# A change to a kernel

A Trainium2 kernel in raw Bass. Each change is traced through the code before it is run; then its result is given, and at the end why.

## The inputs

From the reference program:

~~~python
D_MODEL = 1024
BATCH = 1
SEQ = 256
DEPTH = 2
ATTN_HEADS = 8
HEAD_DIM = 64
ATTN_WIDTH = ATTN_HEADS * HEAD_DIM
CONV_GROUPS = 8
CONV_WIDTH = D_MODEL - ATTN_WIDTH
CONV_KERNEL = 31
MIX_IN = 3 * ATTN_WIDTH + 2 * CONV_WIDTH
ROPE_THETA = 10000.0
MOBA_BLOCK = 256
MOBA_TOPK = 3
MOBA_Q_CHUNK = 32
PEER_HEADS = 8
PEER_NKEYS = 128
PEER_EXPERTS = PEER_NKEYS * PEER_NKEYS
PEER_QDIM = 256
PEER_HALF = PEER_QDIM // 2
PEER_TOPK = 16
PEER_TOK_CHUNK = 128
DEEPNORM_ALPHA = (2 * DEPTH) ** 0.25
DEEPNORM_BETA = (8 * DEPTH) ** -0.25
LN_EPS = 1e-5
kernel_name = "hymba_moba_conformer_peer_deepnorm"
_drawn_inputs = setup_inputs
def setup_inputs(seed: int = 0) -> dict:
    key = jax.random.key(seed)
    ks = jax.random.split(key, 16)
    f32 = jnp.float32
    x = jax.random.normal(ks[0], (BATCH, SEQ, D_MODEL), f32)
    col_scale = jnp.concatenate([
        jnp.ones((2 * ATTN_WIDTH,), f32),
        jnp.full((ATTN_WIDTH,), DEEPNORM_BETA, f32),
        jnp.ones((2 * CONV_WIDTH,), f32)])
    w_in = jax.random.normal(ks[1], (DEPTH, D_MODEL, MIX_IN), f32) * D_MODEL ** -0.5 * col_scale
    conv_w = jax.random.normal(ks[2], (DEPTH, CONV_KERNEL, CONV_WIDTH), f32) * CONV_KERNEL ** -0.5
    conv_b = 0.01 * jax.random.normal(ks[3], (DEPTH, CONV_WIDTH), f32)
    conv_ln_g = 1.0 + 0.01 * jax.random.normal(ks[4], (DEPTH, CONV_WIDTH), f32)
    conv_ln_b = 0.01 * jax.random.normal(ks[5], (DEPTH, CONV_WIDTH), f32)
    w_out = jax.random.normal(ks[6], (DEPTH, D_MODEL, D_MODEL), f32) * D_MODEL ** -0.5 * DEEPNORM_BETA
    ln1_g = 1.0 + 0.01 * jax.random.normal(ks[7], (DEPTH, D_MODEL), f32)
    ln1_b = 0.01 * jax.random.normal(ks[8], (DEPTH, D_MODEL), f32)
    peer_wq = jax.random.normal(ks[9], (DEPTH, D_MODEL, PEER_HEADS * PEER_QDIM), f32) * D_MODEL ** -0.5
    peer_keys = jax.random.normal(ks[10], (DEPTH, PEER_HEADS, 2, PEER_NKEYS, PEER_HALF), f32) * PEER_HALF ** -0.5
    peer_u = jax.random.normal(ks[11], (DEPTH, PEER_EXPERTS, D_MODEL), f32) * D_MODEL ** -0.5
    peer_v = jax.random.normal(ks[12], (DEPTH, PEER_EXPERTS, D_MODEL), f32) * DEEPNORM_BETA
    ln2_g = 1.0 + 0.01 * jax.random.normal(ks[13], (DEPTH, D_MODEL), f32)
    ln2_b = 0.01 * jax.random.normal(ks[14], (DEPTH, D_MODEL), f32)
    return {"x": x, "w_in": w_in, "conv_w": conv_w, "conv_b": conv_b,
            "conv_ln_g": conv_ln_g, "conv_ln_b": conv_ln_b, "w_out": w_out,
            "ln1_g": ln1_g, "ln1_b": ln1_b, "peer_wq": peer_wq, "peer_keys": peer_keys,
            "peer_u": peer_u, "peer_v": peer_v, "ln2_g": ln2_g, "ln2_b": ln2_b}
def setup_inputs(seed=0):
    import zlib
    import numpy as np
    out = dict(_drawn_inputs(seed))
    spreads = {}
    factors = {'conv_b': 2.841, 'conv_ln_g': 3.419, 'conv_ln_b': 3.476}
    for name, (base, spread) in spreads.items():
        noise = np.random.default_rng([zlib.crc32(name.encode()), seed]).standard_normal(out[name].shape)
        drawn = base * np.exp(spread * noise) if base else spread * noise
        out[name] = __import__('jax').numpy.asarray(drawn.astype(out[name].dtype))
    for name, factor in factors.items():
        out[name] = (out[name] * factor).astype(out[name].dtype)
    return out
~~~

## The kernel

This version passes the check below. Parts that the changes do not touch are left out, as marked.

~~~python
from contextlib import ExitStack
import numpy as np
import concourse.bass as bass
from concourse import mybir
P = 128
SEQ, D, DEPTH = 256, 1024, 2
HEADS, DH = 8, 64
AW = HEADS * DH
CW = D - AW
TAPS = 31
PH, NK, TOPK = 8, 128, 16
HC = 2 * PH
ALPHA = (2 * DEPTH) ** 0.25
# ... lines 14 to 17 left out
TT = SEQ // P
KC = D // P
CT = CW // P
PAIRS = HEADS // 2
HALF = D // 2
AG0 = 0
QKV0 = AG0 + 2 * CT
WO0 = QKV0 + 3 * (KC // 2)
WQ0 = WO0 + KC
U0 = WQ0 + HC
V0 = U0 + NK
TILES = V0 + NK
RING = 4
HALF_TILES = U0 + NK - WQ0
UNITS = HALF_TILES // 2
RAW_RING, UNIT_SLOTS, UNIT_SEMS = 8, 8, 4
EARLY = 4
QP_BANKS = 3
BOUND_UNIT = 2.0 ** -26
LEAST = 2.0 ** -100
EXPONENT = 0x7F800000
LN_REACH = float(D) ** 0.5
HI_LEAD, LO_LEAD = 3, 2
WHI_LEAD, WLO_LEAD = 2, 1
GROUP = 8
GROUPS = SEQ // GROUP
GROUP_TILES = NK // 2 // GROUPS
TURN_GROUPS = RING // GROUP_TILES
TABLE_BLOCKS = 6
SHIFTS, SHIFTED = 4, 3
STRIP = P // SHIFTS
# ... lines 49 to 54 left out
PER_CHUNK = TAPS + 3
# ... lines 56 to 58 left out
PROBS_RING = 4
TURNS = NK // RING
LAST = TURNS - 1
TOP_GROUPS = 4
# ... lines 63 to 65 left out
PAIR_HEADS = 2
EXP_TURN, CHOSEN_TURN = 11, 13
G_TURN = TURNS // 2
A_RESTS = ((1, 1, 1, 1), (1, 1, 1, 0)) * 4
# ... lines 70 to 75 stand in the diff
WIDE, NARROW = 4, 4
WIDE_SUMS = WIDE * TOPK
SUMS = WIDE_SUMS + (TOPK - WIDE) * NARROW
assert (WIDE + 1) * (NARROW + 1) > TOPK
# ... lines 80 to 84 left out
        self.one = (self.sem, unit)
# ... lines 86 to 102 left out
    def ended(self, turn, turns=1):
        assert turn.n == turn.per_turn, (turn.n, turn.per_turn)
        self.n += turns * turn.n
def build(nc, x_in, stream, keys_t, conv_p, ln_p, rope, causal, x1_dram, out):
    f32, f32r, u32, bf16, f16 = (mybir.dt.float32, mybir.dt.float32r, mybir.dt.uint32,
                                 mybir.dt.bfloat16, mybir.dt.float16)
    ALU, ACT = mybir.AluOpType, mybir.ActivationFunctionType
    X = mybir.AxisListType.X
    ds = bass.ds
    ctx = ExitStack()
    with ctx:
        start = (nc.sbuf_base + 31) // 32 * 32
        used = [start]
        def place(name, shape, dt=f32, at=None):
            size = int(np.prod(shape[1:])) * (2 if dt in (bf16, f16) else 4)
            if at is None:
                at = used[0]
                used[0] += size
            return nc.alloc_sbuf_tensor_at(name, shape, dt, offset=at)
        raw = place("raw", [P, RING, D])
# ... lines 123 to 126 left out
        half_w = place("half_tiles", [P, RING, 2, D], f16, at=lo_at)
# ... lines 128 to 135 left out
        ident = place("ident", [P, P])
        iota = place("iota", [P, P])
        key_block = place("key_blocks", [P, 5, SEG], f16)
# ... lines 139 to 149 stand in the diff
        xt_at = used[0]
        xt = place("xt", [P, KC, 2, SEQ], f32r)
# ... lines 152 to 157 stand in the diff
        act = used[0]
        h = place("h", [P, NK * SEQ])
        assert used[0] <= nc.sbuf_top, used[0]
# ... lines 161 to 163 left out
        def inside(name, at, shape, dt=f32):
            assert at + int(np.prod(shape[1:])) * 4 <= NK * SEQ * 4
            return place(name, shape, dt, at=act + at)
# ... lines 167 to 189 left out
        spread = [inside(f"spread_taps{n}", at, [P, SHIFTS, TAP_STEPS[n], STRIP])
                  for n, at in enumerate((79872, 95232, 99328))]
        mixed = inside("mixed", 104320, [P, KC, 2, SEQ], f32r)
# ... lines 193 to 198 stand in the diff
        s_sb = inside("scores", s_at, [P, TT * HC * NK])
        t0 = s_at + TT * HC * NK * 4
        top_iu = inside("top_index_u", t0 + 2048, [P, TT, HC, TOPK], u32)
# ... lines 202 to 226 left out
        ln_sum, ln_mean, ln_squares = piece(2 * TT), piece(TT), piece(TT)
# ... lines 228 to 230 left out
        bank = [ctx.enter_context(nc.psum_tensor(f"bank{n}", [P, 512], f32)) for n in range(8)]
        acc_banks = bank[0:4]
        ring_banks = bank[4:8]
        ag_banks = [bank[2 * c:2 * c + 2] for c in range(CT)]
        conv_banks = {1: bank[5], 2: bank[7], 3: bank[6]}
        pt_bank, pv_bank = bank[4], bank[5]
        sums_bank, total_bank = bank[6], bank[7]
# ... lines 238 to 244 stand in the diff
        squared, summed_ps = signal("unit_squared", UNITS), signal("unit_sum_ps", UNITS)
        bound_made = signal("unit_bound_made", UNITS)
        unit_made, back_made = signal("unit_made", UNITS), signal("unit_back_made", UNITS)
# ... lines 248 to 250 left out
        hi_done = signal("hi_done", TILES)
        lo_done = [signal(f"lo_done{j}", TILES // RING) for j in range(RING)]
        tile_used = signal("tile_used", TILES, primed=RING)
# ... lines 254 to 284 left out
        x1_kept, x1_back = signal("x1_in_dram", TT, 16), signal("x1_back", TT, 16)
# ... lines 286 to 299 left out
        g_ps, w_done = signal("gate_matrix_ps", 2 * GROUPS), signal("w_done", 2 * GROUPS, primed=2)
        whi_done, wlo_done = signal("w_hi_done", NK), signal("w_lo_done", NK)
# ... lines 302 to 307 left out
        def whole_number(column):
            return column.bitcast(mybir.dt.int32)
        def raw_of(f):
            return early_raw[:, f, :] if f < EARLY else raw_8[:, (f - EARLY) % RAW_RING, :]
# ... lines 312 to 317 stand in the diff
            return early_in[q] if 2 * q < EARLY else unit_in[(q - EARLY // 2) % UNIT_SEMS]
        def unit_loaded(layer, q):
            before = 0 if 2 * q < EARLY else (q - EARLY // 2) // UNIT_SEMS
# ... lines 321 to 323 left out
        def _(sp):
            def load(turn, rows, j):
                sp.wait_ge(*lo_done[j](0, turn))
                sp.dma_start(raw[:, j, :], stream[ds((RING * rows + j) * P, P), :])\
                  .then_inc(*raw_in[j].one)
# ... lines 329 to 333 left out
            turns = TILES // RING
            attn, conv = WO0 // RING, WO0 // RING + 1
            for layer in range(DEPTH):
# ... lines 337 to 354 left out
                for f in range(HALF_TILES):
                    n = WQ0 + f
                    if f == 0:
                        sp.wait_ge(*normed(layer, CT))
                        sp.wait_ge(*qk_ps(layer, 4))
                    elif EARLY <= f < EARLY + RING:
                        before = n - 2 * RING
                        sp.wait_ge(*lo_done[before % RING](layer, before // RING + 1))
                    elif EARLY + RING <= f < EARLY + RAW_RING:
                        sp.wait_ge(*tile_used(layer, n - 3 * RING + 1))
                    elif f >= EARLY + RAW_RING:
                        before = n - RAW_RING
# ... lines 367 to 375 stand in the diff
                    sp.wait_ge(*x_ready(DEPTH - 1, 2 * t + c + 1))
                    sp.dma_start(out[t * P:(t + 1) * P, cols], x[:, t, cols])\
                      .then_inc(*out_done.one)
            sp.wait_ge(*out_done(0, 2 * TT))
        @block.gpsimd
        def _(pool):
# ... lines 382 to 399 left out
              .then_inc(*strips_summed.one)
            pool.wait_ge(*strips_summed(0, 2))
            nc.gpsimd.tensor_tensor(strip_sum[:, :], strip_part[:, :], diagonal(3), ALU.add)\
# ... lines 403 to 408 stand in the diff
                nc.gpsimd.tensor_scalar(x_peak[:, 3:4], x_peak[:, 2:3], LEAST, None, ALU.max)\
                  .then_inc(*x_unit.one)
                pool.wait_ge(*x_power(layer, 1))
# ... lines 412 to 414 left out
                nc.gpsimd.tensor_scalar(x_peak[:, 6:7], x_peak[:, 4:5], 2.0 ** -15, None,
                                        ALU.mult).then_inc(*x_unit.one)
                pool.wait_ge(*x_unit(layer, 4))
                nc.gpsimd.tensor_scalar(x_peak[:, 7:8], whole_number(x_peak[:, 6:7]),
                                        float(-63 << 23), None, ALU.add).then_inc(*x_unit.one)
                pool.wait_ge(*x_unit(layer, 5))
                for q in range(UNITS):
                    slot = slice(q % UNIT_SLOTS, q % UNIT_SLOTS + 1)
                    pool.wait_ge(*bound_made(layer, q + 1))
                    nc.gpsimd.tensor_scalar(whole_number(to_half[:, slot]),
                                            whole_number(bound[:, slot]), -1.0, float(191 << 23),
                                            ALU.mult, ALU.add).then_inc(*unit_made.one)
# ... lines 427 to 449 stand in the diff
                def slot_of(f):
                    return slice(f // 2 % UNIT_SLOTS, f // 2 % UNIT_SLOTS + 1)
                def half_head(f):
                    n = WQ0 + f
                    act.wait_ge(*unit_made(layer, f // 2 + 1))
                    act.wait_ge(*tile_used(layer, n - RING + 1))
                    nc.scalar.activation(half_w[:, n % RING, 0, :], raw_of(f), ACT.Copy,
                                         scale=to_half[:, slot_of(f)]).then_inc(*hi_done.one)
                def square(q):
# ... lines 459 to 461 left out
                    nc.scalar.activation(unread[:, :, :], raw_unit(q), ACT.Square,
                                         accum_out=squares[:, q % 2:q % 2 + 1])\
# ... lines 464 to 700 left out
                def w_head(i, j):
                    i, j = i + j // RING, j % RING
                    act.wait_ge(*tile_used(layer, RING * i + (V0 + j - RING + 1)))
                    nc.scalar.activation(ws[:, j, 0, :], h[:, ds(i * (RING * SEQ) + j * SEQ, SEQ)],
                                         ACT.Copy).then_inc(*whi_done.one)
                def first_w_heads():
                    act.wait_ge(*w_done(layer, GROUPS))
                    act.wait_ge(*squared(layer, UNITS))
                    for b in range(WHI_LEAD):
                        nc.scalar.activation(ws[:, b, 0, :], h[:, b * SEQ:(b + 1) * SEQ],
                                             ACT.Copy).then_inc(*whi_done.one)
                u_turn(LAST, before_last=first_w_heads)
                def v_turn(i):
# ... lines 714 to 726 stand in the diff
                act.wait_ge(*wlo_done(layer, SEG))
                act.wait_ge(*g_ps(layer, 2 * GROUPS))
                act.dma_start(ln2_g[:, :], ln_p[ds(layer * 4 + 2, 1), :].to_broadcast([P, D]))\
# ... lines 730 to 746 stand in the diff
        def _(dve):
            vec = nc.vector
            dve.wait_ge(*consts_made(0, 1))
# ... lines 750 to 753 left out
            for _ in range(2):
                dve.sem_inc(w_done.sem, 1)
            vec.memset(eps[:, :], EPS).then_inc(*eps_made.one)
            vec.memset(sums_of[:, :], BOUND_UNIT).then_inc(*sums_made.one)
# ... lines 758 to 764 left out
            for layer in range(DEPTH):
                step = Steps(dve, dve_steps, layer * DVE_STEPS, DVE_STEPS)
                def rest(turn, j):
                    turn, j = turn + j // RING, j % RING
                    dve.wait_ge(*hi_done(layer, RING * turn + (j + 1)))
                    vec.tensor_tensor(lo[:, j, :], raw[:, j, :], hi[:, j, :].bitcast(f32),
                                      ALU.subtract).then_inc(*lo_done[j].one)
# ... lines 772 to 778 stand in the diff
                def half_rest(f):
                    n, slot = WQ0 + f, f // 2 % UNIT_SLOTS
                    dve.wait_ge(*hi_done(layer, n + 1))
                    here = half_w[:, n % RING]
                    vec.scalar_tensor_tensor(here[:, 1, :], raw_of(f), to_half[:, slot:slot + 1],
                                             here[:, 0, :], ALU.mult, ALU.subtract)\
# ... lines 785 to 790 stand in the diff
                    else:
                        rest(0, n)
                def x_rests(done):
                    for t, c in ((0, 0), (0, 1), (1, 0), (1, 1)):
                        dve.wait_ge(*xt_hi(layer, done + 2 * t + c + 1))
                        src = ring_banks[2 * t + c][:, :].rearrange("p (k t) -> p k t", k=4)
                        if done:
                            here = xt_half[:, 4 * c:4 * c + 4, :, t * P:(t + 1) * P]
# ... lines 799 to 801 left out
                        else:
                            here = xt[:, 4 * c:4 * c + 4, :, t * P:(t + 1) * P]
                            vec.tensor_tensor(here[:, :, 1, :], src, here[:, :, 0, :].bitcast(f32),
                                              ALU.subtract).then_inc(*xt_lo.one)
# ... lines 806 to 816 stand in the diff
                                          ln_sum[:, 2 * t + 1:2 * t + 2], -1.0 / D,
                                          ALU.add, ALU.mult).then_inc(*ln_meaned.one)
                        dve.wait_ge(*ln_meaned(layer, TT * which + t + 1))
# ... lines 820 to 823 left out
                    def scaled_shift(t):
                        dve.wait_ge(*ln_root(layer, TT * which + t + 1))
# ... lines 826 to 1002 left out
                def peak_of(n, table):
                    dve.wait_ge(*ln1_in(layer, 2))
                    vec.tensor_reduce(x_peak[:, n:n + 1], table[:, :], X, ALU.max,
# ... lines 1006 to 1011 stand in the diff
                vec.tensor_scalar(x_peak[:, 4:5].bitcast(u32), x_peak[:, 3:4].bitcast(u32),
                                  EXPONENT, None, ALU.bitwise_and).then_inc(*x_power.one)
                bound_of(0)
# ... lines 1015 to 1187 left out
                def gated(seg, i, k, slot=0):
                    one_hot, gated_a = gate_slots[seg][slot]
                    dve.wait_ge(*hot_done(layer, seg * GROUPS + TURN_GROUPS * i + (k + 1)))
                    vec.tensor_tensor(
# ... lines 1192 to 1197 left out
                        ALU.mult).then_inc(*gated_done.one)
                def gate_block(seg, i, k):
                    dve.wait_ge(*g_ps(layer, seg * GROUPS + TURN_GROUPS * i + (k + 1)))
# ... lines 1201 to 1214 stand in the diff
                        afters = [(seg, i, k + 1)] if k + 1 < TURN_GROUPS else following
                        for slot, after in enumerate(afters):
                            if not (next_made and k == 0):
                                one_hots(*after, slot)
                        for j in range(GROUP_TILES):
                            rest_beside(seg, i, GROUP_TILES * k + j)
# ... lines 1221 to 1234 stand in the diff
                    for j in range(RING):
                        u_rest(i, j)
                        if i == G_TURN - 1 and j < 2:
                            one_hots(0, 0, j, j)
                            gated(0, 0, j, j)
                dve.wait_ge(*gelu_done(layer, SEG))
                dve.sem_inc(dve_held, 1)
                for i in range(G_TURN - 2):
# ... lines 1243 to 1248 stand in the diff
                dve.sem_inc(dve_held, 1)
# ... lines 1250 to 1264 stand in the diff
        @block.tensor
        def _(pe):
            mm = nc.tensor.matmul
            for _ in range(RING):
                pe.sem_inc(tile_used.sem, 1)
# ... lines 1270 to 1272 left out
            for layer in range(DEPTH):
# ... lines 1274 to 1305 left out
                def first_by_x(n0, dsts, done, ready, clock_products, weight=weight, xt=xt,
# ... lines 1307 to 1328 left out
                    for n, dst in tiles:
                        pe.wait_ge(*lo_done[n % RING](layer, n // RING + 1))
                        for k in range(KC):
                            last = mm(dst, weight(1, n % RING, k), xt[:, k, 0, :], start=False,
                                      stop=k == KC - 1)
                        last.then_inc(*tile_used.one)
                def tokens_by_tile(t, slot, stationary, chunks, banks, first, final):
                    for n, (k, col, c) in enumerate(chunks):
                        dst, cols = banks[c][:, :], slice(col, col + HALF)
# ... lines 1338 to 1341 left out
                        last = mm(dst, stationary(1, t, k), hi[:, slot, cols], start=False,
                                  stop=end)
                    return last
                def by_tile(slot, stationary, chunks, banks, first, final):
# ... lines 1346 to 1354 stand in the diff
                    for j in range(RING):
                        wait(j)
                        last = piece_of(0, j, halves)
                    last.then_inc(*first_summed.one)
                    for c in range(2):
                        for j in range(RING):
                            last = piece_of(1, j, halves[c:c + 1])
                            if c == 1:
                                last.then_inc(*tile_used.one)
                            elif j == RING - 1:
                                last.then_inc(*half_summed.one)
# ... lines 1366 to 1369 left out
                model_banks = [[acc_banks[2 * t], acc_banks[2 * t + 1]] for t in range(TT)]
# ... lines 1371 to 1585 left out
                gates_beside(TURNS - G_TURN - 2, 1)
                for j in range(RING):
                    if j % GROUP_TILES == 0:
                        gate_matrices(0, TURNS - G_TURN - 1, j // GROUP_TILES)
# ... lines 1590 to 1614 stand in the diff
    cos, sin = np.cos(ang), np.sin(ang)
    both = np.stack([np.concatenate([cos, cos], 1), np.concatenate([-sin, sin], 1)], 1)
    return both.reshape(TT, P, 2, DH).transpose(1, 0, 2, 3).astype(np.float32)
def causal_table():
    tri = np.where(np.arange(P)[None, :] <= np.arange(P)[:, None], 0.0, MASKED)
    return np.concatenate([tri, np.zeros((P, P)), tri], 1).astype(np.float32)
def kernel(x, w_in, conv_w, conv_b, conv_ln_g, conv_ln_b, w_out, ln1_g, ln1_b,
# ... lines 1622 to 1625 left out
    L = DEPTH
# ... lines 1627 to 1630 left out
    stream = np.concatenate([ag.reshape(L, -1, D), qkv.reshape(L, -1, D), w_out,
# ... lines 1632 to 1651 left out
~~~

## The check

Each version is built for the chip and then run in the instruction-level simulator with its race detector on. The run must end, and the outputs must be finite and agree with the reference within bounds. A version can fail by a data race, a semaphore race, a deadlock, NaN or inf, wrong values, a read of memory that it has not written, or a refusal by the build. The simulator fills memory that was never written with NaN and refuses most reads of bytes that still belong to an earlier tile.

## Change 1, to the kernel above

~~~diff
--- before.py
+++ after.py
@@ -70,6 +70,13 @@
 B_RESTS = ((1, 1, 1, 1),) * 4
 C_RESTS = (0, 1, 0, 1, 0, 1, 0, 1) * 2
 MATCH_SUMS = 4
+V_TILES = NK // 2
+V_GROUPS = V_TILES // RING
+V_TURN = TURNS - V_GROUPS
+V_RAW_GROUPS, V_SLOTS = 3, 4
+V_RAW = V_RAW_GROUPS * RING
+V_AHEAD = 2
+X_ADDED_AT = (5, 6)
 PARTS = 2
 GATE_UNIT = 2.0 ** 15
 SEG = NK // 2
@@ -139,11 +146,15 @@
         gate_part = place("gate_part", [P, GROUPS, PARTS, GROUP, 2], f16)
         pad = used[0]
         sums_of = place("bound_sums", [P, P], bf16)
-        bound = place("unit_bound", [P, UNIT_SLOTS])
+        bound = place("unit_bound", [P, UNITS])
         to_half = place("to_half", [P, UNIT_SLOTS])
         from_half = place("from_half", [P, UNIT_SLOTS])
         x_peak = place("x_peak", [P, 8])
         ident_h = place("ident_h", [P, P], f16)
+        v_bound = place("v_bound", [P, 2 * V_SLOTS])
+        v_to_half, v_back = place("v_to_half", [P, 2 * V_SLOTS]), place("v_back", [P, 2 * V_SLOTS])
+        w_unit = place("w_unit", [P, 8])
+        v_squares = place("v_squares", [P, 8])
         squares = place("unit_squares", [P, 2])
         assert used[0] <= pad + 1152
         used[0] = pad + 1152
@@ -152,6 +163,8 @@
         xt_half = place("xt_half", [P, KC, 2, SEQ], f16, at=xt_at + KC * SEQ * 4)
         unread = place("squares_unread", [P, 2, D], bf16, at=xt_at)
         ws = place("w_split", [P, RING, 2, SEQ], f32r, at=xt_at)
+        w_half = place("w_half", [P, RING, 2, SEQ], f16, at=xt_at + KC * SEQ * 4)
+        v_unread = place("v_squares_unread", [P, 2, D], bf16, at=xt_at + KC * SEQ * 4 + 4096)
         ones = place("ones", [P, P])
         ident_b, tri = place("ident_b", [P, P], bf16), place("causal", [P, P], bf16)
         small = place("small", [P, 160])
@@ -193,6 +206,8 @@
         res = inside("residual", 120832, [P, TT, D])
         early_raw = inside("early_raw", 36864, [P, EARLY, D])
         ln_spare = inside("ln_squares_unused", 86016, [P, D])
+        v_raw = inside("v_raw", 8192, [P, V_RAW, D])
+        v_sum = inside("v_sums", 8192 + V_RAW * D * 4, [P, TT, D])
         qp_t = inside("peer_q_t", 19968, [P, HC, SEQ])
         keys_sb = inside("keys_sb", 67584, [P, HC, NK])
         s_at = (NK * 3 // 4) * SEQ * 4
@@ -238,7 +253,16 @@
         score_banks = bank[6:8]
         def signal(name, per_layer, unit=1, primed=0):
             return Signal(ctx, nc, name, per_layer, unit, primed)
-        raw_in = [signal(f"raw_in{j}", (TILES - HALF_TILES) // RING, 16) for j in range(RING)]
+        raw_in = [signal(f"raw_in{j}", (TILES - HALF_TILES - V_TILES) // RING, 16)
+                  for j in range(RING)]
+        v_in = [signal(f"v_in{r}", 2 * len(range(r // 2, V_GROUPS, V_RAW_GROUPS)), 16)
+                for r in range(2 * V_RAW_GROUPS)]
+        v_squared, v_summed = signal("v_squared", 2 * V_GROUPS), signal("v_sum_ps", V_GROUPS)
+        v_bound_made = signal("v_bound_made", V_GROUPS)
+        v_made, v_back_made = signal("v_to_half_made", V_GROUPS), signal("v_back_made", V_GROUPS)
+        v_out, x_added = signal("v_sums_out", 2 * TT * V_GROUPS), signal("x_added", TT)
+        u_top, w_made = signal("u_top_found", 1), signal("w_unit_made", 6)
+        reach_made = signal("x_reach_power_made", 1)
         unit_in = [signal(f"unit_in{s}", 2 * len(range(s, UNITS - EARLY // 2, UNIT_SEMS)), 16)
                    for s in range(UNIT_SEMS)]
         early_in = [signal(f"early_raw_in{q}", 2, 16) for q in range(EARLY // 2)]
@@ -312,6 +336,18 @@
         def raw_unit(q):
             first = 2 * q if 2 * q < EARLY else (2 * q - EARLY) % RAW_RING
             return (early_raw if 2 * q < EARLY else raw_8)[:, first:first + 2, :]
+        def v_place(m):
+            n = V0 + V_TILES + m
+            return n, m // RING, n % RING
+        def v_raw_of(m):
+            return v_raw[:, m % V_RAW, :]
+        def v_slot(g):
+            return slice(g % V_SLOTS, g % V_SLOTS + 1)
+        def v_accs(g):
+            first = 0 if g % 2 else 4
+            return [[bank[first + 2 * t + c] for c in range(2)] for t in range(TT)]
+        def v_sum_bank(g):
+            return bank[7 if g == 0 or g % 2 else 3][:, 0:1]
         def unit_bank(q):
             return bank[5 if q == 0 else 2 if q == 1 else 3][:, SEQ + q % 2:SEQ + q % 2 + 1]
         def unit_loads(q):
@@ -367,9 +403,31 @@
                         sp.wait_ge(*lo_done[before % RING](layer, before // RING + 1))
                     sp.dma_start(raw_of(f), stream[ds((layer * TILES + n) * P, P), :])\
                       .then_inc(*unit_loads(f // 2).one)
-                with sp.Fori(first + V0 // RING, first + turns + (layer + 1 < DEPTH)) as turn:
+                def load_v(m):
+                    n = V0 + V_TILES + m
+                    if m < V_RAW:
+                        sp.wait_ge(*wlo_done(layer, 8 + RING * (m + 1)))
+                    else:
+                        sp.wait_ge(*lo_done[n % RING](layer, (n - V_RAW) // RING + 1))
+                    sp.dma_start(v_raw_of(m), stream[ds((layer * TILES + n) * P, P), :])\
+                      .then_inc(*v_in[m // 2 % (V_RAW // 2)].one)
+                slow = V_TILES - 2 * V_RAW
+                with sp.Fori(first + V0 // RING, first + (V0 + slow) // RING) as turn:
                     for j in range(RING):
                         load(turn, turn, j)
+                for m in range(slow, V_TILES):
+                    turn = first + (V0 + m) // RING
+                    load(turn, turn, m % RING)
+                    if m % 2 == 0:
+                        load_v((m - slow) // 2)
+                for m in range(V_RAW, V_TILES):
+                    load_v(m)
+                if layer + 1 < DEPTH:
+                    for j in range(RING):
+                        before = V0 + V_TILES - RING + j
+                        sp.wait_ge(*lo_done[j](layer, before // RING + 1))
+                        sp.dma_start(raw[:, j, :], stream[ds(((layer + 1) * TILES + j) * P, P), :])\
+                          .then_inc(*raw_in[j].one)
             for t in range(TT):
                 for c in range(2):
                     cols = slice(c * HALF, (c + 1) * HALF)
@@ -403,6 +461,8 @@
               .then_inc(*strips_summed.one)
             for layer in range(DEPTH):
                 pool.wait_ge(*peaks_found(layer, 2))
+                nc.gpsimd.tensor_scalar(w_unit[:, 0:1], x_peak[:, 0:1], x_peak[:, 1:2], LEAST,
+                                        ALU.add, ALU.max).then_inc(*w_made.one)
                 nc.gpsimd.tensor_scalar(x_peak[:, 2:3], x_peak[:, 0:1], LN_REACH, x_peak[:, 1:2],
                                         ALU.mult, ALU.add).then_inc(*x_unit.one)
                 pool.wait_ge(*x_unit(layer, 1))
@@ -427,23 +487,69 @@
                     nc.gpsimd.tensor_scalar(whole_number(from_half[:, slot]),
                                             whole_number(bound[:, slot]), x_peak[:, 7:8], None,
                                             ALU.add).then_inc(*back_made.one)
+                pool.wait_ge(*reach_made(layer, 1))
+                nc.gpsimd.tensor_scalar(w_unit[:, 3:4], whole_number(w_unit[:, 1:2]), -1.0,
+                                        float(309 << 23), ALU.mult, ALU.add).then_inc(*w_made.one)
+                pool.wait_ge(*u_top(layer, 1))
+                pool.wait_ge(*w_made(layer, 2))
+                nc.gpsimd.tensor_scalar(w_unit[:, 4:5], whole_number(w_unit[:, 2:3]), -1.0,
+                                        w_unit[:, 3:4], ALU.mult, ALU.add).then_inc(*w_made.one)
+                pool.wait_ge(*w_made(layer, 3))
+                nc.gpsimd.tensor_scalar(whole_number(w_unit[:, 5:6]), w_unit[:, 4:5],
+                                        float(250 << 23), float(1 << 23), ALU.min, ALU.max)\
+                  .then_inc(*w_made.one)
+                pool.wait_ge(*w_made(layer, 4))
+                nc.gpsimd.tensor_scalar(w_unit[:, 6:7], w_unit[:, 5:6], 1.0 / GATE_UNIT, None,
+                                        ALU.mult).then_inc(*w_made.one)
+                nc.gpsimd.tensor_scalar(w_unit[:, 7:8], whole_number(w_unit[:, 5:6]), -1.0,
+                                        float(190 << 23), ALU.mult, ALU.add)\
+                  .then_inc(*w_made.one)
                 def w_rest(i, j):
                     pool.wait_ge(*whi_done(layer, RING * i + (j + 1)))
                     nc.gpsimd.tensor_tensor(
                         ws[:, j, 1, :], h[:, ds(i * (RING * SEQ) + j * SEQ, SEQ)],
                         ws[:, j, 0, :].bitcast(f32), ALU.subtract).then_inc(*wlo_done.one)
-                with pool.Fori(0, TURNS) as i:
+                def half_w_rest(b):
+                    pool.wait_ge(*whi_done(layer, b + 1))
+                    nc.gpsimd.tensor_tensor(
+                        w_half[:, b % RING, 1, :], h[:, b * SEQ:(b + 1) * SEQ],
+                        w_half[:, b % RING, 0, :], ALU.subtract).then_inc(*wlo_done.one)
+                def v_scale(g):
+                    if g == 0:
+                        pool.wait_ge(*w_made(layer, 6))
+                    pool.wait_ge(*v_bound_made(layer, g + 1))
+                    nc.gpsimd.tensor_scalar(whole_number(v_to_half[:, v_slot(g)]),
+                                            whole_number(v_bound[:, v_slot(g)]), -1.0,
+                                            float(191 << 23), ALU.mult, ALU.add)\
+                      .then_inc(*v_made.one)
+                    nc.gpsimd.tensor_scalar(whole_number(v_back[:, v_slot(g)]),
+                                            whole_number(v_bound[:, v_slot(g)]), w_unit[:, 7:8],
+                                            None, ALU.add).then_inc(*v_back_made.one)
+                with pool.Fori(0, V_TURN - V_AHEAD) as i:
                     for j in range(RING):
                         w_rest(i, j)
+                for i in range(V_TURN - V_AHEAD, TURNS):
+                    for j in range(RING):
+                        if i < V_TURN:
+                            w_rest(i, j)
+                        else:
+                            half_w_rest(RING * i + j)
+                        g = i - (V_TURN - V_AHEAD) - 1
+                        if j == 0 and 0 <= g < V_GROUPS:
+                            v_scale(g)
         @block.scalar
         def _(act):
             act.wait_ge(*consts_made(0, 1))
             for _ in range(RING):
                 act.sem_inc(gelu_done.sem, 1)
             for layer in range(DEPTH):
-                def head(turn, j):
+                def head(turn, j, following=False):
                     turn, j = turn + j // RING, j % RING
-                    after = 0 if turn < WQ0 // RING else HALF_TILES // RING
+                    after = 0
+                    if following:
+                        after = (HALF_TILES + V_TILES) // RING
+                    elif turn >= WQ0 // RING:
+                        after = HALF_TILES // RING
                     act.wait_ge(*raw_in[j](layer, turn - after + 1))
                     act.wait_ge(*tile_used(layer, RING * turn + (j - RING + 1)))
                     nc.scalar.activation(hi[:, j, :], raw[:, j, :], ACT.Copy).then_inc(*hi_done.one)
@@ -714,13 +820,49 @@
                     for j in range(RING):
                         head(i + V0 // RING, j + HI_LEAD)
                         w_head(i, j + WHI_LEAD)
-                with act.Fori(0, G_TURN - 1) as i:
+                def half_v_head(m):
+                    n, g, slot = v_place(m)
+                    act.wait_ge(*v_made(layer, g + 1))
+                    act.wait_ge(*tile_used(layer, n - RING + 1))
+                    nc.scalar.activation(half_w[:, slot, 0, :], v_raw_of(m), ACT.Copy,
+                                         scale=v_to_half[:, v_slot(g)]).then_inc(*hi_done.one)
+                def half_w_head(b):
+                    act.wait_ge(*tile_used(layer, V0 + b - RING + 1))
+                    nc.scalar.activation(w_half[:, b % RING, 0, :], h[:, b * SEQ:(b + 1) * SEQ],
+                                         ACT.Copy).then_inc(*whi_done.one)
+                def v_square(g, pair):
+                    k = 2 * g + pair
+                    if k:
+                        act.wait_ge(*v_squared(layer, k))
+                    if g >= 2:
+                        act.wait_ge(*v_summed(layer, g - 1))
+                    act.wait_ge(*v_in[2 * (g % V_RAW_GROUPS) + pair](
+                        layer, 2 * (g // V_RAW_GROUPS + 1)))
+                    first = RING * (g % V_RAW_GROUPS) + 2 * pair
+                    column = 2 * (g % 2) + pair
+                    nc.scalar.activation(v_unread[:, :, :], v_raw[:, first:first + 2, :],
+                                         ACT.Square, accum_out=v_squares[:, column:column + 1])\
+                      .then_inc(*v_squared.one)
+                def v_window(i, j):
+                    b = RING * i + j
+                    if b + HI_LEAD < V_TILES:
+                        head(0, V0 + b + HI_LEAD)
+                    elif b + HI_LEAD < NK:
+                        half_v_head(b + HI_LEAD - V_TILES)
+                    if b + WHI_LEAD == V_TILES:
+                        act.wait_ge(*w_done(layer, 2 * GROUPS))
+                    if b + WHI_LEAD < V_TILES:
+                        w_head(0, b + WHI_LEAD)
+                    elif b + WHI_LEAD < NK:
+                        half_w_head(b + WHI_LEAD)
+                    g = i - (V_TURN - V_AHEAD)
+                    if j < 2 and g < V_GROUPS:
+                        v_square(g, j)
+                with act.Fori(0, V_TURN - V_AHEAD) as i:
                     v_turn(i)
-                for j in range(RING):
-                    head(G_TURN - 1 + V0 // RING, j + HI_LEAD)
-                    if j + WHI_LEAD == RING:
-                        act.wait_ge(*w_done(layer, 2 * GROUPS))
-                    w_head(G_TURN - 1, j + WHI_LEAD)
+                for i in range(V_TURN - V_AHEAD, V_TURN):
+                    for j in range(RING):
+                        v_window(i, j)
                 act.wait_ge(*x1_kept(layer, TT))
                 for t in range(TT):
                     act.dma_start(x[:, t, :], x1_dram[t * P:(t + 1) * P, :]).then_inc(*x1_back.one)
@@ -730,17 +872,14 @@
                    .then_inc(*ln2_in.one)
                 act.dma_start(ln2_b[:, :], ln_p[ds(layer * 4 + 3, 1), :].to_broadcast([P, D]))\
                    .then_inc(*ln2_in.one)
-                with act.Fori(G_TURN, LAST) as i:
-                    v_turn(i)
-                for j in range(WHI_LEAD, RING):
-                    w_head(LAST, j)
-                for j in range(HI_LEAD, RING):
-                    head(LAST + V0 // RING, j)
+                for i in range(V_TURN, TURNS):
+                    for j in range(RING):
+                        v_window(i, j)
                 nc.scalar.preload_act_table(ACT.Sqrt)
                 root(1, 0)
                 if layer + 1 < DEPTH:
-                    head(0, TILES + AG0)
-                    head(0, TILES + AG0 + 1)
+                    head(0, TILES + AG0, True)
+                    head(0, TILES + AG0 + 1, True)
                     x_head(layer + 1, 0, 0, 0)
                 root(1, 1)
         @block.vector
@@ -772,7 +911,7 @@
                 def bound_of(q):
                     dve.wait_ge(*summed_ps(layer, q + 1))
                     src = unit_bank(q)
-                    slot = slice(q % UNIT_SLOTS, q % UNIT_SLOTS + 1)
+                    slot = slice(q, q + 1)
                     vec.tensor_scalar(bound[:, slot].bitcast(u32), src.bitcast(u32), 1, EXPONENT,
                                       ALU.logical_shift_right, ALU.bitwise_and)\
                        .then_inc(*bound_made.one)
@@ -785,6 +924,43 @@
                        .then_inc(*lo_done[n % RING].one)
                     if f % 2 == 0 and 2 <= f // 2 + 1 < UNITS:
                         bound_of(f // 2 + 1)
+                    if f // 2 + 2 == UNITS and f % 2:
+                        dve.wait_ge(*bound_made(layer, UNITS))
+                        vec.tensor_reduce(w_unit[:, 2:3], bound[:, HC // 2:UNITS], X, ALU.max)\
+                           .then_inc(*u_top.one)
+                def half_v_rest(m):
+                    n, g, slot = v_place(m)
+                    dve.wait_ge(*hi_done(layer, n + 1))
+                    vec.scalar_tensor_tensor(half_w[:, slot, 1, :], v_raw_of(m),
+                                             v_to_half[:, v_slot(g)], half_w[:, slot, 0, :],
+                                             ALU.mult, ALU.subtract).then_inc(*lo_done[slot].one)
+                def v_bound_of(g):
+                    dve.wait_ge(*v_summed(layer, g + 1))
+                    vec.tensor_scalar(v_bound[:, v_slot(g)].bitcast(u32),
+                                      v_sum_bank(g).bitcast(u32), 1, EXPONENT,
+                                      ALU.logical_shift_right, ALU.bitwise_and)\
+                       .then_inc(*v_bound_made.one)
+                def v_sums_out(g, t):
+                    done = 2 * TT * (g + 1)
+                    if t == 0:
+                        dve.wait_ge(*tile_used(layer, V0 + V_TILES + RING * (g + 1)))
+                        if g < 0:
+                            dve.wait_ge(*wlo_done(layer, SEG))
+                        else:
+                            dve.wait_ge(*v_back_made(layer, g + 1))
+                            dve.wait_ge(*v_out(layer, done))
+                    for c in range(2):
+                        here, src = v_sum[:, t, c * HALF:(c + 1) * HALF], v_accs(g)[t][c][:, :]
+                        if g < 0:
+                            vec.tensor_copy(here, src).then_inc(*v_out.one)
+                        else:
+                            vec.scalar_tensor_tensor(here, src, v_back[:, v_slot(g)], here,
+                                                     ALU.mult, ALU.add).then_inc(*v_out.one)
+                def add_x(t, before):
+                    dve.wait_ge(*x1_back(layer, TT))
+                    dve.wait_ge(*v_out(layer, before))
+                    vec.scalar_tensor_tensor(v_sum[:, t, :], x[:, t, :], ALPHA, v_sum[:, t, :],
+                                             ALU.mult, ALU.add).then_inc(*x_added.one)
                 def any_rest(n):
                     if WQ0 <= n < V0:
                         half_rest(n - WQ0)
@@ -806,11 +982,16 @@
                 def layer_norm(which, gain, shift, last):
                     halves = [slice(c * HALF, (c + 1) * HALF) for c in range(2)]
                     def summed(t, c):
-                        cols = halves[c]
-                        step(vec.scalar_tensor_tensor(
-                            res[:, t, cols], x[:, t, cols], ALPHA, acc_banks[2 * t + c][:, :],
-                            ALU.mult, ALU.add,
-                            accum_out=ln_sum[:, 2 * t + c:2 * t + c + 1]))
+                        cols, sums = halves[c], acc_banks[2 * t + c][:, :]
+                        if which:
+                            step(vec.scalar_tensor_tensor(
+                                res[:, t, cols], sums, v_back[:, v_slot(V_GROUPS - 1)],
+                                v_sum[:, t, cols], ALU.mult, ALU.add,
+                                accum_out=ln_sum[:, 2 * t + c:2 * t + c + 1]))
+                        else:
+                            step(vec.scalar_tensor_tensor(
+                                res[:, t, cols], x[:, t, cols], ALPHA, sums, ALU.mult, ALU.add,
+                                accum_out=ln_sum[:, 2 * t + c:2 * t + c + 1]))
                     def centred_gain(t):
                         step.settle()
                         vec.tensor_scalar(ln_mean[:, t:t + 1], ln_sum[:, 2 * t:2 * t + 1],
@@ -1006,6 +1187,9 @@
                                       apply_absolute_value=True).then_inc(*peaks_found.one)
                 peak_of(0, ln1_g)
                 peak_of(1, ln1_b)
+                dve.wait_ge(*w_made(layer, 1))
+                vec.tensor_scalar(w_unit[:, 1:2].bitcast(u32), w_unit[:, 0:1].bitcast(u32),
+                                  EXPONENT, None, ALU.bitwise_and).then_inc(*reach_made.one)
                 pv_rests(PAIRS - 1)
                 rest(0, WQ0 - 1)
                 dve.wait_ge(*x_unit(layer, 2))
@@ -1201,14 +1385,19 @@
                     here = h_blocks[:, seg * SEG:(seg + 1) * SEG,
                                     ds(i * (TURN_GROUPS * GROUP) + k * GROUP, GROUP)]
                     src = (acc_banks, ring_banks)[seg][k % 2][:, :]
+                    scale = w_unit[:, 6:7] if seg else 1.0 / GATE_UNIT
                     vec.scalar_tensor_tensor(here, src.rearrange("p (t b) -> p b t", b=SEG),
-                                             1.0 / GATE_UNIT, here, ALU.mult, ALU.mult)\
+                                             scale, here, ALU.mult, ALU.mult)\
                        .then_inc(*w_done.one)
-                def rest_beside(seg, i, tile):
+                def rest_beside(seg, i, tile, unrolled=False):
                     if seg == 0:
                         u_rest(i + G_TURN, tile)
+                    elif unrolled and RING * i + tile + LO_LEAD >= V_TILES:
+                        half_v_rest(RING * i + tile + LO_LEAD - V_TILES)
                     else:
                         rest(i + V0 // RING, tile + LO_LEAD)
+                    if unrolled and tile == 2:
+                        v_bound_of(i - (V_TURN - V_AHEAD))
                 def turn_by_group(seg, i, following, next_made=False):
                     for k in range(TURN_GROUPS):
                         gate_block(seg, i, k)
@@ -1221,14 +1410,14 @@
                             if j == 0:
                                 for slot, after in enumerate(afters):
                                     gated(*after, slot)
-                def turn_by_pair(seg, i, following):
+                def turn_by_pair(seg, i, following, unrolled=False):
                     for k in range(TURN_GROUPS):
                         gate_block(seg, i, k)
                         after = following[k]
                         if after:
                             one_hots(*after, k)
                         for j in range(GROUP_TILES):
-                            rest_beside(seg, i, GROUP_TILES * k + j)
+                            rest_beside(seg, i, GROUP_TILES * k + j, unrolled)
                             if after and j == 0:
                                 gated(*after, k)
                 for i in range(CHOSEN_TURN + 1, G_TURN):
@@ -1243,6 +1432,7 @@
                     turn_by_pair(0, i, ((0, i + 1, 0), (0, i + 1, 1)))
                 turn_by_pair(0, G_TURN - 2, ((0, G_TURN - 1, 0), None))
                 turn_by_group(0, G_TURN - 1, [(1, 0, 0)])
+                dve.wait_ge(*w_made(layer, 6))
                 dve.wait_ge(*g_ps(layer, GROUPS + 1))
                 one_hots(1, 0, 1)
                 dve.wait_ge(*gelu_done(layer, NK))
@@ -1250,15 +1440,25 @@
                 turn_by_group(1, 0, [(1, 1, 0)], next_made=True)
                 dve.wait_ge(*wlo_done(layer, TABLE_BLOCKS))
                 turn_by_group(1, 1, [(1, 2, 0), (1, 2, 1)])
-                with dve.Fori(2, G_TURN - 1) as i:
+                with dve.Fori(2, V_TURN - V_AHEAD) as i:
                     turn_by_pair(1, i, ((1, i + 1, 0), (1, i + 1, 1)))
-                turn_by_pair(1, G_TURN - 1, (None, None))
-                with dve.Fori(G_TURN, LAST) as i:
+                i = V_TURN - V_AHEAD
+                turn_by_pair(1, i, ((1, i + 1, 0), (1, i + 1, 1)), True)
+                turn_by_pair(1, G_TURN - 1, (None, None), True)
+                for g in range(V_GROUPS):
                     for j in range(RING):
-                        rest(i + V0 // RING, j + LO_LEAD)
-                for j in range(RING - LO_LEAD):
-                    rest(LAST + V0 // RING, j + LO_LEAD)
-                dve.wait_ge(*x1_back(layer, TT))
+                        m = RING * g + j + LO_LEAD
+                        if m < V_TILES:
+                            half_v_rest(m)
+                        if j < TT:
+                            v_sums_out(g - 1, j)
+                        if j == 2 and g + V_AHEAD < V_GROUPS:
+                            v_bound_of(g + V_AHEAD)
+                        if j == 3 and g in X_ADDED_AT:
+                            add_x(X_ADDED_AT.index(g), 2 * TT * (g + 1))
+                dve.wait_ge(*x_added(layer, TT))
+                dve.wait_ge(*v_out(layer, 2 * TT * V_GROUPS))
+                dve.wait_ge(*v_back_made(layer, V_GROUPS))
                 dve.wait_ge(*ln2_in(layer, 2))
                 layer_norm(1, ln2_g, ln2_b, x_ready)
                 assert step.n == DVE_STEPS, step.n
@@ -1346,9 +1546,23 @@
                     for t in range(TT):
                         last = tokens_by_tile(t, slot, stationary, chunks, banks[t], first, final)
                     last.then_inc(*tile_used.one)
-                def last_tiles(wait, stationary):
+                def half_tokens(t, slot, columns, banks, first, final):
+                    tok = slice(t * P, (t + 1) * P)
+                    for c in columns:
+                        dst, cols = banks[c][:, :], slice(c * HALF, (c + 1) * HALF)
+                        mm(dst, w_half[:, slot, 0, tok], half_w[:, slot, 0, cols], start=first,
+                           stop=False)
+                        mm(dst, w_half[:, slot, 0, tok], half_w[:, slot, 1, cols], start=False,
+                           stop=False)
+                        last = mm(dst, w_half[:, slot, 1, tok], half_w[:, slot, 0, cols],
+                                  start=False, stop=final)
+                    return last
+                def last_tiles(wait, stationary=None):
                     halves = [(0, 0, 0), (0, HALF, 1)]
                     def piece_of(t, j, chunks):
+                        if stationary is None:
+                            return half_tokens(t, j, [c for _, _, c in chunks], model_banks[t],
+                                               j == 0, j == RING - 1)
                         return tokens_by_tile(
                             t, j, lambda part, t, k: stationary(part, t, j), chunks,
                             model_banks[t], False, j == RING - 1)
@@ -1590,25 +1804,55 @@
                     u_tile(LAST, j, 0)
                 def v_part(j):
                     return lambda part, t, k: ws[:, j, part, t * P:(t + 1) * P]
-                def v_turn(i, first=False, gates=1):
+                def v_turn(i, first=False, gates=1, final=False, sums=None):
                     for j in range(RING):
                         if gates and j % (gates * GROUP_TILES) == 0:
                             for slot in range(gates):
                                 gate_matrices(1, i, j // GROUP_TILES + slot, slot)
                         v_ready(i, j)
                         by_tile(j, v_part(j), [(0, 0, 0), (0, HALF, 1)], model_banks,
-                                first and j == 0, False)
+                                first and j == 0, final and j == RING - 1)
+                        if sums is not None and j == 2:
+                            v_sum_of(sums)
                 def v_ready(i, j):
                     pe.wait_ge(*lo_done[j](layer, i + (V0 // RING + 1)))
                     pe.wait_ge(*wlo_done(layer, RING * i + (j + 1)))
+                def v_sum_of(g):
+                    pe.wait_ge(*v_squared(layer, 2 * g + 2))
+                    if g == 1:
+                        pe.wait_ge(*v_bound_made(layer, 1))
+                    if g >= 2:
+                        pe.wait_ge(*v_out(layer, 2 * TT * (g - 1)))
+                    for pair in range(2):
+                        column = 2 * (g % 2) + pair
+                        upper = v_squares[:, column:column + 1].bitcast(bf16)[:, 1:2]
+                        last = mm(v_sum_bank(g), sums_of[:, :], upper, start=pair == 0,
+                                  stop=pair == 1)
+                    last.then_inc(*v_summed.one)
+                def half_v_turn(g):
+                    for j in range(RING):
+                        v_ready(V_TURN + g, j)
+                        for t in range(TT):
+                            last = half_tokens(t, j, range(2), v_accs(g)[t], j == 0,
+                                               j == RING - 1)
+                        last.then_inc(*tile_used.one)
+                        if j == 2 and g + V_AHEAD < V_GROUPS:
+                            v_sum_of(g + V_AHEAD)
                 pe.wait_ge(*gelu_done(layer, NK - 2))
                 v_turn(0, first=True, gates=1)
                 v_turn(1, gates=1)
-                with pe.Fori(2, G_TURN) as i:
+                with pe.Fori(2, V_TURN - V_AHEAD) as i:
                     v_turn(i, gates=2)
-                with pe.Fori(G_TURN, LAST) as i:
-                    v_turn(i, gates=0)
-                last_tiles(lambda j: v_ready(LAST, j), lambda part, t, j: v_part(j)(part, t, 0))
+                v_turn(V_TURN - 2, gates=2, sums=0)
+                v_turn(V_TURN - 1, gates=2, final=True, sums=1)
+                pe.wait_ge(*w_done(layer, 2 * GROUPS))
+                for g in range(V_GROUPS - 1):
+                    pe.wait_ge(*v_bound_made(layer, g + 2))
+                    if g:
+                        pe.wait_ge(*v_out(layer, 2 * TT * g))
+                    half_v_turn(g)
+                pe.wait_ge(*v_out(layer, 2 * TT * (V_GROUPS - 1)))
+                last_tiles(lambda j: v_ready(LAST, j))
 def rope_table():
     inv = np.power(np.float32(10000.0), -np.arange(0, DH, 2, dtype=np.float32) / DH)
     ang = np.arange(SEQ, dtype=np.float32)[:, None] * inv[None, :].astype(np.float32)
~~~

### Trace

1. The hunks in order:
 - Constants: V_TILES 64, V_GROUPS 16, V_TURN 16, V_RAW 12, V_SLOTS 4, V_AHEAD 2.
 - SBUF: `bound` widens to UNITS. New columns are `v_bound`, `v_to_half`, `v_back`, `w_unit`, `v_squares`. `w_half` and `v_unread` alias xt. `v_raw` and `v_sum` alias h.
 - Signals: `raw_in` shrinks. `v_in`, `v_squared`, `v_summed`, `v_out`, `x_added`, `u_top`, `w_made` and others are new.
 - Helpers: slots, PSUM banks 0-3 or 4-7 for accumulation, bank 3 or 7 for sums.
 - SP: loads of the last 64 V tiles into `v_raw`, next-layer loads listed apart.
 - GpSimd: `w_unit` arithmetic, `half_w_rest`, `v_scale`.
 - ScalarE: `head(..., following)`, `half_v_head`, `v_square`, `v_window`.
 - VectorE: `u_top`, `half_v_rest`, `v_bound_of`, `v_sums_out`, `add_x`, `summed`, scale from `w_unit`, new closing loop.
 - TensorE: `half_tokens`, `v_sum_of`, `half_v_turn`, changed `last_tiles`.

2. Space. Offsets: WQ0 = 28, U0 = 44, V0 = 172, TILES = 300, HALF_TILES = 144, UNITS = 72. `v_raw` covers h bytes 8192 to 57344 and `v_sum` 57344 to 65536, which is h blocks 8-55 and 56-63. xt is 16384 bytes: ws takes 0-8192, `w_half` 8192-12288, `v_unread` 12288-16384. The three do not overlap. The new columns sit under `assert used[0] <= pad + 1152`. In bytes: 256 + 288 + 32 + 32 + 32 + 256 + 32 + 32 + 32 + 32 + 32 + 8 = 1064, within 1152.

3. Does a load into `v_raw` overwrite live h? Tile m covers blocks 8+4m to 11+4m and waits `wlo_done(layer, 8 + RING * (m + 1))`, or 12+4m. For m = 0 that is 12 (blocks 0-11 split), for m = 11 it is 56. `wlo_done` follows the ScalarE read through `whi_done`. For m = 12, `lo_done[n % RING](layer, (n - V_RAW) // RING + 1)` names tile m = 0. Closed.

4. `v_in` counts. Sem r = m//2 % 6 receives two loads per use. `v_square(g, pair)` waits 2*(g//3+1) on sem 2*(g%3)+pair. The next load on it follows `half_v_rest` of the old group, which depends on `v_made` and so on both squares. No increment can slip in early.

5. `raw_in`. Per layer (300-144-64)/4 = 23. V tile 63 is turn 58: 58-36+1 = 23. The following head at turn 75 uses 75-52+1 = 24, the first load of the next layer. SP issues it after `lo_done` 59, V tile 60+j. Counts agree.

6. PSUM. Group 0 accumulates in banks 4-7 after `w_done(2 * GROUPS)` and `v_bound_made(2)`, so banks 4, 5 and the bank 7 sum are read. Sum 2 goes to bank 3 after `v_out(4)`, when the first-half sums have left. Group 1 takes banks 0-3 after `v_bound_made(3)` and `v_out(4)`. Sum 3 goes to bank 7 after `v_out(8)`, group 0 out. Last: group 15 starts after `v_out(60)`, groups -1 to 13 out. The start flags fall on j == 0 in each bank. Closed.

7. Could the lookahead deadlock? At turn 15+g, `half_v_head(4g)` waits `v_made(g+1)`. GpSimd issues it after block 60+4g and `v_bound_made(g+1)`. VectorE reaches that bound at turn 14+g, tile 2. The TensorE sum follows tile 58+4g, and the squares are issued at blocks 56+4g and 57+4g. For g = 3, the load of m = 13 waits for the rest of m = 1, headed at block 62, before block 68. For g = 15 the same distances hold. No cycle.

8. Slots and scales. `v_bound`, `v_to_half` and `v_back` reuse slot g%4. `v_sum_of(g)` waits `v_out(4(g-1))`, groups up to g-3, so group g-4's `v_back` has been read. `v_squares` column reuse waits `v_summed(layer, g - 1)`. `w_unit` columns 3 to 7 are read after `w_made` 2, 3, 4 and 6. Writers precede readers.

9. `v_sum` on VectorE. `v_sums_out(-1)` copies and lifts `v_out` to 4. `v_sums_out(0, 0)` waits `v_out(4)`, then reads and writes in place. So same-engine read-after-write is guarded even with other instructions between. `add_x(0, 24)` stands at g = 5, j = 3. `v_out(24)` means groups -1 to 4 are out, so its own read is guarded. It writes `v_sum[:, 0, :]` and increments only `x_added`.

10. Which wait orders the next reader of those bytes? At g = 6, j = 0 VectorE issues `half_v_rest(26)`, which waits `hi_done`, then `v_sums_out(5, 0)`. Its waits are `tile_used(layer, 260)`, `v_back_made(layer, 6)` and `v_out(layer, 24)`. Tile 259 is m = 23, whose rest was issued before `add_x(0)`. `v_out` stood at 24 already before `add_x(0)`. `v_back_made(6)` comes from a bound made earlier. None of the three depends on the completion of `add_x(0)`. The only wait on `x_added` is `dve.wait_ge(*x_added(layer, TT))` after the loop.

11. The same for t = 1. `add_x(1, 28)` is at g = 6, j = 3. `v_sums_out(6, 1)` at g = 7, j = 1 has no wait of its own. The t = 0 part waited `v_out(28)`, reached before `add_x(1)`, and `tile_used(264)`, m = 27, whose rest also precedes it. Again nothing covers the write.

12. Does queue order close it? The Trainium skill's page "VectorE: DVE Perf Modes" states that DRAIN does not make a same-engine read-after-write safe and that a semaphore is needed. It also records that one intervening VectorE instruction removed the stale reads it measured. Here `half_v_rest(26)` intervenes, so the chip would probably return right values. An ordering by semaphore is still missing. The kernel's own waits, `v_out(done)` and `bound_made(layer, UNITS)`, guard reads with instructions between as well.

13. xt in the next layer. `w_half` is read by TensorE until the end of `last_tiles`. `x_head(layer + 1, 0, 0, 0)` needs transposes queued behind them, and the skill's TensorE page says matmuls complete in order. `v_unread`'s last write was waited for through `v_made`. `res` covers h blocks 118-125, written after `first_summed`, which follows `wlo_done(128)`. Closed. The placements of ln2_g and x are left out.

14. Weighing. Counts, banks, slots and progress close. The one open place is `v_sum` between `add_x` and the next `v_sums_out`, a read and overwrite of bytes whose writer only raises `x_added`. It exists on every schedule in both layers, for t = 0 and t = 1. The values would probably be right, so the forecast is a reported data race, with a pass possible if the detector takes the intervening instruction as ordering.

Verdict before the run: it fails with a data race (chance of passing: 30 in 100).

### Result

The version failed with a data race.

~~~text
RaceCondition: Single-core race (core 0)
READ(v_sums_125) without proper synchronization with prior op WRITE(v_sums_125) which is DVE instruction #1054, but this READ is only synchronized with DVE instructions through #1050.
Prior Instruction I-7899 : DVE TensorScalarPtr wait:S[v_sums_out]>=24 out=[dt.float32@v_sums_125_set:[[2048, 128], [1, 1024]]] in=[dt.float32@x_54_set:[[2048, 128], [1, 1024]], 1.4142135623730951, dt.float32@v_sums_125_set:[[2048, 128], [1, 1024]]] op0=AluOpType.mult reverse0=False op1=AluOpType.add reverse1=False apply_transpose=False is_tensor_scalar_addr=False is_scalar_tensor_tensor=True is_tensor_tensor_scan=False negate_second_output=False  update:S[x_added]++1
Current Instruction I-7905 : DVE TensorScalarPtr wait:S[v_sums_out]>=24 out=[dt.float32@v_sums_125_set:[[2048, 128], [1, 512]]] in=[dt.float32@bank0_set:[[512, 128], [1, 512]], dt.float32@v_back_70_set+1:[[8, 128], [1, 1]], dt.float32@v_sums_125_set:[[2048, 128], [1, 512]]] op0=AluOpType.mult reverse0=False op1=AluOpType.add reverse1=False apply_transpose=False is_tensor_scalar_addr=False is_scalar_tensor_tensor=True is_tensor_tensor_scan=False negate_second_output=False  update:S[v_sums_out]++1
~~~

## Trying a fix

Steps 10 and 11 found it: I-7899 is `add_x(0, 24)`, raising only `x_added`; I-7905 is `v_sums_out(5, 0)`, still waiting `v_out` 24. Reads of `v_sum` there, and in `v_sums_out(6, 1)`, need waits on `x_added` 1 and 2.

~~~diff
--- before.py
+++ after.py
@@ -950,4 +950,6 @@
                             dve.wait_ge(*v_back_made(layer, g + 1))
                             dve.wait_ge(*v_out(layer, done))
+                    if g == X_ADDED_AT[t]:
+                        dve.wait_ge(*x_added(layer, t + 1))
                     for c in range(2):
                         here, src = v_sum[:, t, c * HALF:(c + 1) * HALF], v_accs(g)[t][c][:, :]
~~~

`X_ADDED_AT[t]` gives a wait for 1 at g = 5, t = 0 and for 2 at g = 6, t = 1, each issued after the `add_x` that supplies the count, so no deadlock arises. Later groups are ordered by `v_out` as before. No count or byte changes. The second increment is issued after the first wait. What remains is a fault hidden behind this one, most likely at the layer boundary, where many lines are left out. Chance of passing: 80 in 100.

The patched version passed the check.

The run confirms that, with both waits in, the check reports no race and no second fault; the patched version was not run on a chip. The patch cures the fault: each wait stands at the first read after its `add_x`, so nothing issued before that read is held for the update. The second wait, for t = 1, was not tested alone. No part of the change is given up.

## Why change 1 failed

The rule, from the message, is that a same-engine read needs an ordering from the writer's completion. Before the change there was no `v_sum`: `summed` added x to the sums straight from PSUM into `res`, so no update in between had to be awaited.

On a chip, `half_v_rest(26)` stands between the two. The skill page measured that one intervening Vector instruction removes the stale read in its cases, so harm is unlikely; this pair was not run on a chip.

The trace in hindsight. The forecast of the trace was right, by the right cause. Step 10 decided it, and its count holds: 2·2·6 = 24.

Step 11's second pair is the same fault by the same count, 2·2·7 = 28, though the first run stopped before it; the patched version orders it too. Step 14's doubt, whether the detector takes an intervening instruction as an ordering, is settled: here it does not. Step 13 rested partly on left-out lines, for the `x_head` transposes and the wait on `first_summed`; the check of the patched version reported nothing there.

To carry over. When an in-place accumulation on VectorE gains an extra update that raises its own semaphore, check that the next read of those bytes is ordered after that update's completion, by a wait on that semaphore or on a count that can be reached only after it, or by an explicit drain, and not just by a count already reached before the update.
